# A change to a kernel

A Trainium2 kernel in raw Bass for eight cores. Each change is traced through the code before it is run; then its result is given, and at the end why.

## The inputs

From the reference program:

~~~python
D_MODEL = 1024
BATCH = 1
SEQ = 512
DEPTH = 2
N_HEADS = 16
D_NOPE = 64
D_V = 64
D_CQ = 256
D_CKV = 128
IDX_HEADS = 8
IDX_DIM = 64
TOPK_MAX = 256
Q_BLOCK = 128
W_IN_COLS = D_CQ + D_CKV + IDX_DIM + IDX_HEADS
CONV_WIDTH = 31
D_FF = 4 * D_MODEL
NUM_BUCKETS = 32
MAX_EXACT = 16
MAX_DISTANCE = 128
EPS = 1e-6
N_ATTN_LAYERS = (DEPTH + 1) // 2
N_CONV_LAYERS = DEPTH // 2
kernel_name = "dsa_conformer_interleaved_hybrid"
_drawn_inputs = setup_inputs
def setup_inputs(seed: int = 0) -> dict:
    key = jax.random.key(seed)
    ks = iter(jax.random.split(key, 32))
    nrm = lambda shape, scale: jax.random.normal(next(ks), shape, jnp.float32) * scale
    gain = lambda shape: 1.0 + 0.05 * jax.random.normal(next(ks), shape, jnp.float32)
    nA, nB, D = N_ATTN_LAYERS, N_CONV_LAYERS, D_MODEL
    return {
        "x": nrm((BATCH, SEQ, D), 1.0),
        "norm_mix": gain((DEPTH, D)),
        "norm_mlp": gain((DEPTH, D)),
        "norm_final": gain((D,)),
        "rel_bias": nrm((NUM_BUCKETS, N_HEADS), 0.5),
        "attn_w_in": nrm((nA, D, W_IN_COLS), D ** -0.5),
        "attn_q_norm": gain((nA, D_CQ)),
        "attn_kv_norm": gain((nA, D_CKV)),
        "attn_kidx_norm": gain((nA, IDX_DIM)),
        "attn_w_qidx": nrm((nA, D_CQ, IDX_HEADS * IDX_DIM), D_CQ ** -0.5),
        "attn_w_uq": nrm((nA, D_CQ, N_HEADS * D_NOPE), D_CQ ** -0.5),
        "attn_w_uk": nrm((nA, D_CKV, N_HEADS, D_NOPE), D_CKV ** -0.5),
        "attn_w_uv": nrm((nA, D_CKV, N_HEADS, D_V), D_CKV ** -0.5),
        "attn_w_o": nrm((nA, N_HEADS * D_V, D), (N_HEADS * D_V) ** -0.5),
        "conv_w_pw1": nrm((nB, D, 2 * D), D ** -0.5),
        "conv_b_pw1": nrm((nB, 2 * D), 0.02),
        "conv_w_dw": nrm((nB, CONV_WIDTH, D), CONV_WIDTH ** -0.5),
        "conv_b_dw": nrm((nB, D), 0.02),
        "conv_ln_g": gain((nB, D)),
        "conv_ln_b": nrm((nB, D), 0.02),
        "conv_w_pw2": nrm((nB, D, D), D ** -0.5),
        "conv_b_pw2": nrm((nB, D), 0.02),
        "mlp_w_up": nrm((DEPTH, D, D_FF), D ** -0.5),
        "mlp_w_down": nrm((DEPTH, D_FF, D), D_FF ** -0.5),
    }
def setup_inputs(seed=0):
    import zlib
    import numpy as np
    out = dict(_drawn_inputs(seed))
    spreads = {}
    factors = {'attn_kv_norm': 3.133,
     'conv_b_pw1': 6.557,
     'conv_b_dw': 3.889,
     'conv_ln_b': 7.811,
     'conv_b_pw2': 4.455,
     'conv_ln_g': 3.833}
    for name, (base, spread) in spreads.items():
        noise = np.random.default_rng([zlib.crc32(name.encode()), seed]).standard_normal(out[name].shape)
        drawn = base * np.exp(spread * noise) if base else spread * noise
        out[name] = __import__('jax').numpy.asarray(drawn.astype(out[name].dtype))
    for name, factor in factors.items():
        out[name] = (out[name] * factor).astype(out[name].dtype)
    return out
~~~

## The kernel

This version passes the check below. Parts that the changes do not touch are left out, as marked.

~~~python
from contextlib import ExitStack
import concourse.bass as bass
from concourse import mybir
from concourse.alu_op_type import AluOpType as ALU
F32 = mybir.dt.float32
ACT = mybir.ActivationFunctionType
AXIS = mybir.AxisListType
CORES = 8
P = 128
SEQ, D, D_FF = 512, 1024, 4096
KT = D // P
HEADS, D_HEAD = 16, 64
# ... lines 13 to 21 left out
OWN = SEQ // CORES
HALO = 32
ROWS = OWN + HALO
KB = SEQ // P
NEAR = SEQ - ROWS - MAX_DISTANCE
BAND = SEQ - NEAR
REV = ROWS - 1 + BAND
# ... lines 29 to 47 stand in the diff
BATCH = 4
TAP_GROUPS, FIRST_SUMMED = 4, 2
SCALAR_BATCHES = ((1, 3, 5, 7), (1, 3, 5, 7), (1, 3), (1, 3, 7))
VECTOR_BATCHES = (((0,), (2,), (4,), (6,)), ((0,), (2,), (4,), (6,)), ((0, 2), (4, 6), (5, 7)), ((0, 2), (4, 5, 6)))
SUM_ORDER = {2: ("v0", "s0", "v1", "s1", "v2"), 3: ("s0", "v0", "s1", "s2", "v1")}
SCALAR_DONE = [sum(len(b) for b in SCALAR_BATCHES[:g]) for g in range(TAP_GROUPS)]
# ... lines 54 to 56 left out
TAP_STEPS = 11
# ... lines 58 to 60 left out
def program(nc, keys_t, own_t, own_x, causal, vectors, w_in, rel_bias, buckets, w_qidx, w_uq, w_uk, w_uv, b_pw1,
# ... lines 62 to 64 left out
    with ctx:
        def sb(name, shape, dt=F32):
            return ctx.enter_context(nc.sbuf_tensor(name, shape, dt))
        def sem(name):
            return ctx.enter_context(nc.semaphore(name))
        ring = sb("ring", [P, RING, CHUNK])
        attn_b = sb("attn_b", [P, 4096])
        sa = sb("sa", [P, 4096])
        sc = sb("sc", [P, 5120])
        x = sb("x", [ROWS, D])
# ... lines 75 to 81 stand in the diff
            return ap.rearrange("p (k n) -> p k n", n=n)
        attn_a = ring[:, EARLY:RING, :].rearrange("p c n -> p (c n)")
        band = tiles(attn_a[0:ROWS, 0:HEADS * BAND], BAND)
        ckv = tiles(attn_a[:, 3584:4096], P)
        lg = tiles(attn_a[0:ROWS, 4096:4096 + HEADS * SEQ], SEQ)
# ... lines 87 to 94 left out
        relu_s = tiles(sa[0:ROWS, 2624:3648], SEQ)
        score = sc[0:ROWS, 0:512]
        pT, oT, o = tiles(sc[:, 1536:2304], KB * ROWS), tiles(sc[:, 3840:4608], ROWS), tiles(sc[0:ROWS, 512:768], P)
        caus = sc[0:ROWS, 4608:5120]
        sqk, ssum = tiles(sc[:, 0:1024], SEQ), sc[:, 1024:1536]
# ... lines 100 to 108 stand in the diff
        act_taps, tap_sums, dve_taps = ([attn_b[:, 512 * i:512 * i + 512].rearrange("p (m j n) -> p m j n", m=2, n=OWN)
                                         for i in r] for r in (range(4), range(4, 6), range(6, 8)))
        extra_taps = sc[:, 1792:2304].rearrange("p (m j n) -> p m j n", m=2, n=OWN)
# ... lines 112 to 121 stand in the diff
        wsc = small[0:ROWS, 40:48]
        m8 = small[0:ROWS, 48:56]
        rmax, nmax, sums, rsum = (small[0:ROWS, 56 + 16 * i:72 + 16 * i] for i in range(4))
        ms, rr = [small[0:ROWS, 120 + i:121 + i] for i in range(4)], [small[0:ROWS, 124 + i:125 + i] for i in range(4)]
        ms3 = [small[0:OWN, 222 + i:223 + i] for i in range(2)]
        mean = small[:, 128:192]
        inv, root, step = (sc[:, 1536 + OWN * i:1536 + OWN * i + OWN] for i in range(3))
# ... lines 129 to 150 stand in the diff
        x_in = [sem(f"x_in{i}") for i in range(len(X_PARTS))]
        ring_in = [sem(f"ring_in{i}") for i in range(RING)]
        def col(v, k=0):
            return vec[:, v + k:v + k + 1]
        def at(c):
# ... lines 156 to 163 stand in the diff
            return ps[:, 4 + g, :].rearrange("p (m j n) -> p m j n", m=2, n=OWN)
        def in_batch(b):
            return min(BATCH, TAPS - BATCH * b)
        def slot_free(sp, c):
            if c >= RING:
                sp.wait_ge(used, c - RING + 1)
# ... lines 170 to 178 left out
        def _(sp):
            sp.dma_start(vec[:, :], vectors).then_inc(vec_in, 16)
            for i, (first, end) in enumerate(X_PARTS):
                sp.dma_start(xkT[:, first:end, :], keys_t[:, first:end, :]).then_inc(x_in[i], 16)
                sp.dma_start(win[:, first:end, :], w_in[:, first:end, :]).then_inc(x_in[i], 16)
# ... lines 184 to 191 left out
            sp.wait_ge(rev_rdy, 1)
# ... lines 193 to 196 left out
            for c in range(CHUNKS):
                slot_free(sp, c)
                sp.dma_start(at(c), weights[c]).then_inc(ring_in[c % RING], 16)
                if c == C_MLP0 + 12:
                    sp.wait_ge(x_rdy, 2)
                    sp.dma_start(bp1.rearrange("p k n -> p (k n)"), b_pw1.to_broadcast([ROWS, 2 * D])).then_inc(bias_in, 16)
                    sp.dma_start(bp2, b_pw2.to_broadcast([OWN, D])).then_inc(bias_in, 16)
                    sp.dma_start(nfin, norm_final.to_broadcast([OWN, D])).then_inc(nfin_in, 16)
            sp.wait_ge(y_rdy, 2)
            sp.dma_start(out, y).then_inc(out_done, 16)
            sp.wait_ge(out_done, 16)
        @block.gpsimd
        def _(pool):
            pool.memset(ident[:, :], 0.0).then_inc(const_rdy, 1)
            pool.memset(ones[:, :], 1.0).then_inc(const_rdy, 1)
            pool.wait_ge(const_rdy, 2)
# ... lines 213 to 235 left out
        def _(act):
# ... lines 237 to 272 left out
            act.activation(ckvT, ps[:, 6, :], ACT.Copy, scale=col(V_KVN)).then_inc(kT_rdy, 1)
            act.wait_ge(qi_mm, 1)
            act.activation(qiT.rearrange("p k n -> p (k n)"), ps[:, 4, 0:4 * ROWS], ACT.Copy).then_inc(qi_rdy, 1)
# ... lines 276 to 279 left out
            for h in range(IDX_HEADS):
# ... lines 281 to 283 left out
                act.activation(relu_s[:, h % 2, :], ps[0:ROWS, 3 + h % 2, :], ACT.Relu).then_inc(sc_relu, 1)
            queries(0)
            queries(1)
            def take_values(*parts):
                for n in parts:
                    act.wait_ge(val_mm, n + 1)
                    act.activation(val[:, n // 2, 512 * (n % 2):512 * (n % 2) + 512], ps[:, 3 - n % 2, :],
                                   ACT.Copy).then_inc(val_rdy, 1)
            take_values(0, 1)
            latents = qlT.rearrange("p (g m e) n -> p g e m n", m=4, e=2)
            for n in range(4):
                act.wait_ge(ql_mm, n + 1)
                act.activation(latents[:, n % 2, n // 2], tiles(ps[:, (1, 4, 5, 0)[n], 0:4 * ROWS], ROWS),
                               ACT.Copy).then_inc(ql_rdy, 1)
            take_values(2, 3)
            load_table(ACT.Exp)
            for h in range(HEADS):
# ... lines 301 to 303 left out
                act.activation(lg[:, h, :], ps[0:ROWS, 6 + h % 2, :], ACT.Copy).then_inc(lg_rdy, 1)
            for t in range(HEADS + 5):
# ... lines 306 to 310 left out
                if 0 <= h < HEADS:
# ... lines 312 to 314 left out
                    act.activation(pT[:, h % 2, :], ps[:, h % 2, 0:KB * ROWS], ACT.Copy).then_inc(pt_rdy, 1)
                if t % 2 == 0 and t >= 6:
                    pair = (t - 6) // 2
                    act.wait_ge(ot_mm, pair + 1)
                    act.activation(oT[:, pair, :], ps[:, 4 + pair % 2, 0:ROWS], ACT.Copy).then_inc(ot_rdy, 1)
            def norm_stat(n, rows):
                act.wait_ge(x_rdy, 2 * n + 2)
# ... lines 322 to 363 stand in the diff
                act.wait_ge(ag_rdy, g + 1)
                act.activation(ag[:, g % 2, 256:512], ag[:, g % 2, 256:512], ACT.Sigmoid).then_inc(sig_rdy, 1)
            def multiply_taps(g, number):
                b = SCALAR_BATCHES[g][number]
                if g > FIRST_SUMMED:
                    if number < len(SCALAR_BATCHES[g - 1]):
                        act.wait_ge(batch_summed, summed(g - 1, f"s{number}"))
                elif g:
                    act.wait_ge(tap, tap_added(g - 1, number))
                for m in range(2):
                    for i in range(BATCH * b, BATCH * b + in_batch(b)):
                        w = col(V_DW, TAPS * (2 * g + m) + i)
                        first = number == i - BATCH * b == 0
# ... lines 377 to 380 left out
            def take_gated(g):
                act.wait_ge(ut_mm, g + 1)
                half = tiles(ps[:, 2 + g % 2, 0:2 * ROWS], ROWS)
                two = slice(2 * g, 2 * g + 2)
                act.activation(uT[:, two, 0:OWN], half[:, :, 0:OWN], ACT.Copy).then_inc(ut_rdy, 1)
                act.activation(uT[:, two, OWN:ROWS], half[:, :, OWN:ROWS], ACT.Copy, scale=col(V_HALO)).then_inc(ut_rdy, 1)
            take_gated(0)
            for g in range(4):
                act.wait_ge(ut_rdy, 2 * g + 2)
# ... lines 390 to 395 left out
            for half in range(2):
                t = slice(HALF * OWN * half, HALF * OWN * (half + 1))
                act.wait_ge(dev_rdy, half + 1)
                act.activation(dsq[:, t], dev[:, t], ACT.Square, scale=D ** -0.5).then_inc(dsq_rdy, 1)
# ... lines 400 to 402 left out
            for k in range(KT):
                t = slice(OWN * k, OWN * k + OWN)
                act.wait_ge(z_rdy, k // HALF + 1)
                act.activation(sz[:, t], z[:, t], ACT.Silu, scale=col(V_LNG, k), bias=col(V_LNB, k)).then_inc(silu_rdy, 1)
# ... lines 407 to 409 left out
            for half in range(2):
                t = slice(512 * half, 512 * half + 512)
                act.wait_ge(x_rdy, 7 + half)
                act.activation(last_squares[:, half, :], x[0:OWN, t], ACT.Square, scale=D ** -0.5,
                               accum_out=ms3[half]).then_inc(ss_rdy, 1)
            square_root(root10[0:OWN, 0:1], inv10[0:OWN, 0:1])
            act.wait_ge(rr_rdy, 4)
            act.activation(y[:, 512:1024], y[:, 512:1024], ACT.Copy, scale=rr[3][0:OWN, :]).then_inc(y_rdy, 1)
        @block.vector
        def _(dve):
            links = [0]
            def link(ins):
                links[0] += 1
                ins.then_inc(chain, 1)
                dve.wait_ge(chain, links[0])
            roots = [0]
            def inverse_root(dst, v, i, y, t):
# ... lines 427 to 432 left out
                return dve.tensor_tensor(dst, y, t, ALU.mult)
            def row_inverse_root(dst, mean_square, rows):
                v = v10[0:rows, 0:1]
                link(dve.tensor_scalar(v, mean_square, EPS, None, ALU.add))
                return inverse_root(dst, v, inv10[0:rows, 0:1], root10[0:rows, 0:1], step10[0:rows, 0:1])
# ... lines 438 to 448 stand in the diff
                dve.tensor_scalar(win[:, k, :], win[:, k, :], col(V_MIX0, k), None, ALU.mult).then_inc(win_rdy, 1)
            dve.wait_ge(own_stat, 1)
            dve.wait_ge(ones_rdy, 3)
            dve.tensor_scalar(v10[0:ROWS, 9:10], sso, EPS, None, ALU.add)
            dve.tensor_scalar(v5[0:ROWS, 4:5], sso, EPS, None, ALU.add)
            dve.wait_ge(ss_mm, 1)
            link(dve.tensor_scalar(v5[:, 0:4], ps[:, 5, 0:4], EPS, None, ALU.add))
            dve.wait_ge(stat_rdy, 2 * KB)
            dve.wait_ge(own_stat, 2)
# ... lines 458 to 466 left out
            dve.wait_ge(rev_mm, 1)
            dve.tensor_copy(revs, ps[0:HEADS, 7, 0:REV]).then_inc(rev_rdy, 1)
            dve.wait_ge(cqT_mm, 1)
            for n in range(2):
                dve.tensor_scalar(cqT[:, n, :], ps[:, 5, 128 * n:128 * n + ROWS], col(V_QN, n), None, ALU.mult).then_inc(
                    cqT_rdy, 1)
            for b in range(KB):
                dve.wait_ge(ckv_rdy, b + 1)
                dve.tensor_scalar(tiles(kid[:, b, :], IDX_DIM), ps[:, b, D_CKV:KV_COLS].unsqueeze(1).to_broadcast([P, 2, IDX_DIM]),
                                  r10[:, 4 + b:5 + b], None, ALU.mult).then_inc(kid_rdy, 1)
            dve.wait_ge(kT_mm, 2)
            dve.tensor_scalar(kidT, ps[:, 7, :], col(V_KIN), None, ALU.mult).then_inc(kT_rdy, 1)
            dve.wait_ge(caus_in, 16)
            dve.wait_ge(cq_rdy, 2)
            for h in range(IDX_HEADS):
# ... lines 482 to 484 left out
                dve.scalar_tensor_tensor(score, relu_s[:, h % 2, :], wsc[:, h:h + 1], score if h else caus, ALU.mult,
                                         ALU.add).then_inc(sc_acc, 1)
# ... lines 487 to 492 left out
            dve.tensor_scalar(score, score, TAKEN, MASKED, ALU.not_equal, ALU.mult).then_inc(mask_rdy, 1)
            dve.wait_ge(mask_rdy, 1)
            dve.tensor_tensor(score, score, caus, ALU.add).then_inc(mask_rdy, 1)
            dve.wait_ge(mask_rdy, 2)
            for t in range(HEADS + 4):
                if t < HEADS:
# ... lines 499 to 502 left out
                    dve.tensor_scalar(nmax[:, t:t + 1], rmax[:, t:t + 1], -1.0, None, ALU.mult).then_inc(nm_rdy, 1)
                if t % 2 == 1 and t >= 5:
                    pair = (t - 5) // 2
                    two = slice(2 * pair, 2 * pair + 2)
                    dve.wait_ge(ex_rdy, 2 * pair + 2)
                    dve.reciprocal(rsum[:, two], sums[:, two]).then_inc(rc_rdy, 1)
                    dve.wait_ge(rc_rdy, pair + 1)
                    dve.wait_ge(pv_mm, 2 * pair + 2)
                    if pair >= 2:
# ... lines 512 to 521 stand in the diff
                    four = slice(4 * half, 4 * half + 4)
                    dve.tensor_tensor(dst[:, four, :], tiles(ps[:, 2 + half, 0:4 * rows], rows),
# ... lines 524 to 557 stand in the diff
            dve.wait_ge(rr_rdy, 2)
            dve.wait_ge(bias_in, 32)
            def gates(g):
                dve.wait_ge(used, C_PW1 + 2 * g + 2)
                if g >= 2:
                    dve.wait_ge(u_rdy, g - 1)
                dve.scalar_tensor_tensor(ag[:, g % 2, :], ps[0:ROWS, g % 2, :], rr[1], bp1[:, g, :], ALU.mult,
                                         ALU.add).then_inc(ag_rdy, 1)
# ... lines 566 to 571 left out
            def convolve(g):
                sums, first = tap_sums[g % 2], TAP_STEPS * g
                def multiply(number, dst):
                    dve.tensor_tensor(dst, *windows(g, VECTOR_BATCHES[g][number][0]), ALU.mult).then_inc(tap, 1)
                def add(products, after):
                    dve.wait_ge(tap, first + after)
                    n = products.shape[2]
                    dve.tensor_tensor(sums[:, :, 0:n, :], sums[:, :, 0:n, :], products, ALU.add).then_inc(tap, 1)
# ... lines 580 to 582 left out
                dve.wait_ge(ut_rdy, 2 * g + 2)
# ... lines 584 to 588 left out
                dve.wait_ge(tap, first + 5)
# ... lines 590 to 596 left out
                dve.wait_ge(tap, first + TAP_STEPS)
                dve.tensor_reduce(tiles(conv, OWN)[:, 2 * g:2 * g + 2, :], sums.rearrange("p m j n -> p m n j"), AXIS.X,
                                  ALU.add).then_inc(conv_rdy, 1)
            def take_sums(g):
                dve.wait_ge(batch_summed, summed(g, SUM_ORDER[g][-1]))
                dve.tensor_reduce(tiles(conv, OWN)[:, 2 * g:2 * g + 2, :], batch_sums(g).rearrange("p m j n -> p m n j"), AXIS.X,
                                  ALU.add).then_inc(conv_rdy, 1)
            def multiply_for_sums(g):
                dve.wait_ge(ut_rdy, 2 * g + 2)
# ... lines 606 to 632 left out
            dve.wait_ge(mean_mm, 1)
            link(dve.tensor_scalar(mean, ps[:, 4, 0:OWN], 1.0 / D, None, ALU.mult))
            for half in range(2):
                t = slice(HALF * OWN * half, HALF * OWN * (half + 1))
                dve.tensor_tensor(tiles(dev[:, t], OWN), tiles(conv[:, t], OWN), over(mean, HALF), ALU.subtract).then_inc(
                    dev_rdy, 1)
            dve.wait_ge(var_mm, 1)
            link(dve.tensor_reduce(variance, ps[:, 5, 0:HALF * OWN].rearrange("p (k n) -> p n k", n=OWN), AXIS.X, ALU.add))
            link(dve.tensor_scalar(variance, variance, EPS, None, ALU.add))
            link(inverse_root(rstd, variance, inv, root, step))
            for half in range(2):
                t = slice(HALF * OWN * half, HALF * OWN * (half + 1))
# ... lines 645 to 666 stand in the diff
                t = slice(512 * half, 512 * half + 512)
                dve.wait_ge(x_rdy, 7 + half)
                last = dve.tensor_tensor(y[:, t], x[0:OWN, t], nfin[:, t], ALU.mult)
            link(last)
            dve.wait_ge(ss_rdy, 5)
            link(dve.tensor_tensor(ms3[0], ms3[0], ms3[1], ALU.add))
            row_inverse_root(rr[3][0:OWN, :], ms3[0], OWN).then_inc(rr_rdy, 1)
            dve.wait_ge(rr_rdy, 4)
            dve.tensor_scalar(y[:, 0:512], y[:, 0:512], rr[3][0:OWN, :], None, ALU.mult).then_inc(y_rdy, 1)
        @block.tensor
        def _(pe):
# ... lines 678 to 680 left out
            pe.wait_ge(const_rdy, 3)
            keep_clock("first inputs", 6)
            for k in range(KT + 1):
                if k < KT:
                    pe.wait_ge(win_rdy, k + 1)
                    for b in range(KB):
                        last = pe.matmul(ps[:, b, 0:KV_COLS], xkT[:, k, P * b:P * b + P], win[:, k, 0:KV_COLS], start=k == 0,
                                         stop=k == KT - 1)
                        if k == KT - 1:
                            last.then_inc(kv_mm, 1)
# ... lines 691 to 695 left out
            last.then_inc(own_mm, 1)
            pe.wait_ge(rel_in, 32)
            pe.matmul(ps[0:HEADS, 7, 0:REV], relb, onehot, start=True, stop=True).then_inc(rev_mm, 1)
            pe.wait_ge(ssum_add, KT)
            for b in range(KB):
                last = pe.matmul(ps[:, 5, b:b + 1], ssum[:, P * b:P * b + P], ones[:, 0:1], start=True, stop=True)
            last.then_inc(ss_mm, 1)
# ... lines 703 to 708 left out
            pe.wait_ge(ckv_rdy, KB)
# ... lines 710 to 765 left out
            def values(h):
                pair, e = h // 2, h % 2
                pe.wait_ge(pt_rdy, h + 1)
                if e == 0 and pair >= 2:
                    pe.wait_ge(o_rdy, pair - 1)
                for k in range(KB):
# ... lines 772 to 787 stand in the diff
                if t == 2:
                    keep_clock("first probabilities", 5)
                if t < HEADS:
                    pe.wait_ge(ex_rdy, t + 1)
                    if t >= 2:
# ... lines 793 to 799 left out
                if t % 2 == 0 and 4 <= t < HEADS + 4:
                    pair = (t - 4) // 2
                    pe.wait_ge(o_rdy, pair + 1)
                    if pair >= 2:
                        pe.wait_ge(ot_rdy, pair - 1)
                    pe.transpose(ps[:, 4 + pair % 2, 0:ROWS], o[:, pair % 2, :], ident[0:ROWS, 0:ROWS]).then_inc(ot_mm, 1)
                if t % 2 == 0 and t >= 6:
                    out_product((t - 6) // 2)
            def transposed_rows(n, rows):
                for half in range(2):
                    pe.wait_ge(x_rdy, 2 * n + half + 1)
                    for t in range(4):
                        k = 4 * half + t
# ... lines 813 to 869 stand in the diff
                for j in range(GROUPS):
                    if j + 2 < GROUPS:
                        up(j + 2)
                    if j + 1 < GROUPS:
                        by_feature(j + 1)
# ... lines 875 to 886 stand in the diff
                if g >= 2:
                    pe.wait_ge(ut_rdy, 2 * g - 2)
                for t in range(2):
                    last = pe.transpose(ps[:, 2 + g % 2, ROWS * t:ROWS * t + ROWS], u[:, g % 2, P * t:P * t + P],
                                        ident[0:ROWS, 0:ROWS])
                last.then_inc(ut_mm, 1)
# ... lines 893 to 898 left out
            for g in range(4):
                if g >= 2:
                    pe.wait_ge(ag_rdy, g - 1)
                for part in range(2):
                    c = C_PW1 + 2 * g + part
                    if g == 0:
                        pe.wait_ge(xg_rdy, 3 + part)
# ... lines 906 to 912 left out
                    last.then_inc(used, 1)
            def sum_batch(g, name):
# ... lines 915 to 921 left out
                first, last = (summed(g, SUM_ORDER[g][i]) for i in (0, -1))
# ... lines 923 to 933 left out
            mean_sums(3).then_inc(mean_mm, 1)
            keep_clock("deviations", 0)
            for half in range(2):
                pe.wait_ge(dsq_rdy, half + 1)
                last = pe.matmul(ps[:, 5, 0:HALF * OWN], ones[:, :], dsq[:, HALF * OWN * half:HALF * OWN * (half + 1)],
# ... lines 939 to 949 stand in the diff
def kernel(**inputs):
    import math as _math
    import numpy as _np
    import concourse.bacc as _bacc
    from concourse import mybir as _mybir
    from concourse.bass_utils import run_bass_kernel_spmd as _run
    a = {name: _np.asarray(v) for name, v in inputs.items()}
    def by_partition(w):
        return _np.ascontiguousarray(w.reshape(-1, P, w.shape[-1]).transpose(1, 0, 2))
# ... lines 959 to 971 stand in the diff
        return order
    pw1 = a["conv_w_pw1"][0].reshape(D, 2, 4, 256).transpose(2, 0, 1, 3).reshape(4, D, 512)
# ... lines 974 to 980 stand in the diff
    c_q, c_kv, k_idx, w_idx = _np.split(w_in, [D_CQ, D_CQ + D_CKV, D_CQ + D_CKV + IDX_DIM], axis=1)
    vectors = [cols(a["norm_mix"][0]), cols(a["norm_mlp"][0]), cols(a["norm_mix"][1]), cols(a["norm_mlp"][1]),
               cols(a["attn_q_norm"][0]), cols(a["conv_b_dw"][0]), cols(a["conv_ln_g"][0]), cols(a["conv_ln_b"][0]),
               a["conv_w_dw"][0][::-1].T.reshape(KT, P, TAPS).transpose(1, 0, 2).reshape(P, KT * TAPS),
               cols(a["attn_kv_norm"][0]), _np.concatenate([a["attn_kidx_norm"][0]] * 2)[:, None]]
# ... lines 986 to 1000 left out
    xs = a["x"][0]
    rows, slots = _np.arange(ROWS), _np.arange(SEQ)
    maps = []
    for core in range(CORES):
# ... lines 1005 to 1007 left out
        own = _np.ascontiguousarray(keys[::-1][:ROWS])
        token = newest - SEQ + 1 + slots
        visible = (slots[None, :] <= SEQ - 1 - rows[:, None]) & (token[None, :] >= 0)
        halo = _np.full((P, 1), 1.0 if core else 0.0, _np.float32)
# ... lines 1012 to 1022 left out
~~~

## The check

Each version is built for the chip and then run in the instruction-level simulator with its race detector on. The run must end, and the outputs must be finite and agree with the reference within bounds. A version can fail by a data race, a semaphore race, a deadlock, NaN or inf, wrong values, a read of memory that it has not written, or a refusal by the build. The simulator fills memory that was never written with NaN and refuses most reads of bytes that still belong to an earlier tile.

## Change 1, to the kernel above

~~~diff
--- before.py
+++ after.py
@@ -29,19 +29,19 @@
 X_PARTS = ((0, 1), (1, 2), (2, 4), (4, 6), (6, 8))
 X_PART = tuple(i for i, (first, end) in enumerate(X_PARTS) for _ in range(first, end))
 CHUNK = 2048
-FF = 512
+FF = 1024
 GROUPS = D_FF // FF
 C_WO, C_MLP0 = 0, 4
-C_PW1 = C_MLP0 + 4 * GROUPS
+C_PW1 = C_MLP0 + 8 * GROUPS
 C_PW2 = C_PW1 + 8
 C_MLP1 = C_PW2 + 4
-CHUNKS = C_MLP1 + 4 * GROUPS
+CHUNKS = C_MLP1 + 8 * GROUPS
 RING, EARLY = 18, 10
 def mlp_chunk(layer, kind, j):
     first = (C_MLP0, C_MLP1)[layer]
     if kind == "up":
-        return first + (2 * j if j < 2 else 4 * j - 4)
-    return first + min(4 * j + 6, 4 * GROUPS - 2 * (GROUPS - j))
+        return first + (4 * j if j < 2 else 8 * j - 4)
+    return first + min(8 * j + 8, 8 * GROUPS - 4 * (GROUPS - j))
 V_MIX0, V_MLP0, V_MIX1, V_MLP1, V_QN, V_BDW, V_LNG, V_LNB, V_DW = 0, 8, 16, 24, 32, 34, 42, 50, 58
 V_KVN = V_DW + KT * TAPS
 V_KIN, V_HALO, V_ALL = V_KVN + 1, V_KVN + 2, V_KVN + 3
@@ -75,7 +75,6 @@
         vec = sb("vec", [P, V_ALL])
         ident = sb("ident", [P, P])
         ones = sb("ones", [P, P])
-        fold_own, fold_halo = sb("fold_own", [P, OWN]), sb("fold_halo", [P, OWN])
         small = sb("small", [P, 240])
         ps = ctx.enter_context(nc.psum_tensor("ps", [P, 8, 512], F32))
         def tiles(ap, n):
@@ -100,9 +99,9 @@
         junk = sc[:, 2304:3328]
         relb, onehot, revs = sc[0:NB, 3328:3344], sc[0:NB, 3344:3344 + REV], sc[0:HEADS, 3840:3840 + REV]
         bp1, bp2, nfin = tiles(sa[0:ROWS, 0:2048], 512), sa[0:OWN, 2048:3072], sa[0:OWN, 3072:4096]
-        up_sum, up_part = tiles(sc[0:ROWS, 0:1024], FF), tiles(attn_b[0:ROWS, 0:1024], FF)
-        relu_h, hT0 = attn_b[:, 1024:1408], [tiles(attn_b[:, 1408 + 384 * b:1792 + 384 * b], ROWS) for b in range(2)]
-        own_parts, halo_parts = tiles(attn_b[:, 0:1024], FF), tiles(attn_b[:, 2176:3200], FF)
+        relu_own, relu_halo = tiles(attn_b[:, 0:1024], 512), tiles(attn_b[:, 1024:1536], 256)
+        hid_own = [attn_b[:, 1536 + 512 * b:2048 + 512 * b] for b in range(2)]
+        hid_halo = [attn_b[:, 2560 + 256 * b:2816 + 256 * b] for b in range(2)]
         xg = tiles(sc[:, 1024:1792], ROWS)
         h3T, ag, u = tiles(sc[:, 1792:2560], ROWS), tiles(sc[0:ROWS, 2560:3584], 512), tiles(sc[0:ROWS, 3584:4096], 256)
         uT, conv, dev, dsq = tiles(sc[:, 4096:4864], ROWS), sc[:, 0:512], sc[:, 512:1024], sc[:, 1024:1536]
@@ -112,10 +111,8 @@
         vec_taps = {2: (*tap_sums, dve_taps[0]), 3: (dve_taps[1], act_taps[3])}
         further_taps = {2: dve_taps[1], 3: extra_taps}
         z, sz, squares = sc[:, 2560:3072], sc[:, 3072:3584], sc[:, 2560:3584]
-        up_sum1, up_part1 = tiles(sc[0:OWN, 0:1024], FF), tiles(attn_b[0:OWN, 0:1024], FF)
-        relu_h1, hT1 = attn_b[:, 1024:1280], [tiles(sc[:, 1024 + 256 * b:1280 + 256 * b], OWN) for b in range(2)]
         x3g = tiles(sc[:, 1536:2048], OWN)
-        last_squares = tiles(sc[0:OWN, 0:1024], FF)
+        last_squares = tiles(sc[0:OWN, 0:1024], 512)
         y = sc[0:OWN, 3584:4608]
         v5, ms9, v10, r10 = small[:, 0:5], small[:, 5:14], small[:, 14:24], small[:, 24:34]
         sso = small[0:ROWS, 34:35]
@@ -129,22 +126,22 @@
         inv10, root10, step10 = (small[:, 192 + 10 * i:202 + 10 * i] for i in range(3))
         variance, rstd = sc[:, 1728:1792], sc[:, 4608:4672]
         (vec_in, own_in, xo_in, rel_in, caus_in, wq_in, wu_in, rev_out, band_in, bias_in, out_done, const_rdy,
-         fold_rdy, win_rdy, sqk_rdy, ssum_add, ss_mm, rev_mm, rev_rdy, kv_mm, own_mm, stat_rdy, own_stat, ckv_rdy,
+         win_rdy, sqk_rdy, ssum_add, ss_mm, rev_mm, rev_rdy, kv_mm, own_mm, stat_rdy, own_stat, ckv_rdy,
          kid_rdy, cq_rdy, kT_mm, kT_rdy, cqT_mm, cqT_rdy, qi_mm, qi_rdy, qh_mm, qh_rdy, sc_mm, sc_relu, sc_acc, taken,
          mask_rdy, ql_mm, ql_rdy, lg_mm, lg_rdy, bias_added, lgd_rdy, nm_rdy, ex_rdy, rc_rdy, pt_mm, pt_rdy, pv_mm,
-         o_rdy, ot_mm, ot_rdy, x_rdy, ss_rdy, rr_rdy, used, xt_mm, xg_rdy, part_rdy, sum_rdy, hrelu_rdy, hid_rdy, ht_mm,
-         own_part, halo_part, fold_mm, chain, ag_rdy, sig_rdy, u_rdy, ut_mm, ut_rdy, tap, mean_mm, dev_rdy, dsq_rdy,
+         o_rdy, ot_mm, ot_rdy, x_rdy, ss_rdy, rr_rdy, used, xt_mm, xg_rdy, relu_rdy, hid_rdy, ht_mm,
+         halo_mm, chain, ag_rdy, sig_rdy, u_rdy, ut_mm, ut_rdy, tap, mean_mm, dev_rdy, dsq_rdy,
          var_mm, z_rdy, silu_rdy, bp2_add, table_rdy, act_taps_rdy, conv_rdy, val_mm, val_rdy, inv_rdy, root_rdy,
          ones_rdy, y_rdy, nfin_in, batch_summed, vec_taps_rdy) = (
             sem(name) for name in (
                 "vec_in", "own_in", "xo_in", "rel_in", "caus_in", "wq_in", "wu_in", "rev_out", "band_in", "bias_in",
-                "out_done", "const_rdy", "fold_rdy", "win_rdy", "sqk_rdy", "ssum_add", "ss_mm", "rev_mm", "rev_rdy",
+                "out_done", "const_rdy", "win_rdy", "sqk_rdy", "ssum_add", "ss_mm", "rev_mm", "rev_rdy",
                 "kv_mm", "own_mm", "stat_rdy", "own_stat", "ckv_rdy", "kid_rdy", "cq_rdy", "kT_mm", "kT_rdy",
                 "cqT_mm", "cqT_rdy", "qi_mm", "qi_rdy", "qh_mm", "qh_rdy", "sc_mm", "sc_relu", "sc_acc", "taken",
                 "mask_rdy", "ql_mm", "ql_rdy", "lg_mm", "lg_rdy", "bias_added", "lgd_rdy", "nm_rdy", "ex_rdy",
                 "rc_rdy", "pt_mm", "pt_rdy", "pv_mm", "o_rdy", "ot_mm", "ot_rdy", "x_rdy", "ss_rdy", "rr_rdy",
-                "used", "xt_mm", "xg_rdy", "part_rdy", "sum_rdy", "hrelu_rdy", "hid_rdy", "ht_mm", "own_part",
-                "halo_part", "fold_mm", "chain", "ag_rdy", "sig_rdy", "u_rdy", "ut_mm", "ut_rdy", "tap", "mean_mm",
+                "used", "xt_mm", "xg_rdy", "relu_rdy", "hid_rdy", "ht_mm",
+                "halo_mm", "chain", "ag_rdy", "sig_rdy", "u_rdy", "ut_mm", "ut_rdy", "tap", "mean_mm",
                 "dev_rdy", "dsq_rdy", "var_mm", "z_rdy", "silu_rdy", "bp2_add", "table_rdy", "act_taps_rdy",
                 "conv_rdy", "val_mm", "val_rdy", "inv_rdy", "root_rdy", "ones_rdy", "y_rdy", "nfin_in",
                 "batch_summed", "vec_taps_rdy"))
@@ -156,8 +153,10 @@
             return ring[:, c % RING, :]
         def chunk_wait(engine, c):
             engine.wait_ge(ring_in[c % RING], 16 * (c // RING + 1))
-        def product_wait(engine, layer, kind, j, chunks=2):
-            engine.wait_ge(used, mlp_chunk(layer, kind, j) + chunks)
+        def product_wait(engine, layer, kind, j):
+            engine.wait_ge(used, mlp_chunk(layer, kind, j) + 4)
+        def own_half(half):
+            return ps[OWN * half:OWN * half + OWN, 6, :]
         def tap_added(g, number):
             return TAP_STEPS * g + (3, 7, 9, 11)[number]
         def batch_sums(g):
@@ -322,42 +321,34 @@
                 act.activation(squares[0:rows, :] if n else junk[0:rows, :], x[0:rows, :], ACT.Square, scale=D ** -0.5,
                                accum_out=ms[n][0:rows, :]).then_inc(ss_rdy, 1)
             def mlp(layer):
-                part, relu, hidden = (up_part1, relu_h1, hT1) if layer else (up_part, relu_h, hT0)
-                def take_parts(j):
+                def take_rows(j):
                     n, b = GROUPS * layer + j, j % 2
                     product_wait(act, layer, "up", j)
                     if j >= 2:
-                        act.wait_ge(sum_rdy, n - 1)
-                    last = act.activation(part[0:OWN, b, :], ps[OWN:P, b, :], ACT.Copy)
+                        act.wait_ge(ht_mm, n - 1)
+                    last = act.activation(relu_own[:, b, :], ps[:, b, :], ACT.Relu)
                     if not layer:
-                        last = act.activation(part[OWN:ROWS, b, :], ps[HALO:2 * HALO, 2 + b, :], ACT.Copy)
-                    last.then_inc(part_rdy, 1)
+                        last = act.activation(relu_halo[:, b, :], ps[:, 2 + b, 0:256], ACT.Relu)
+                    last.then_inc(relu_rdy, 1)
                 def take_hidden(j):
                     n, b = GROUPS * layer + j, j % 2
                     act.wait_ge(ht_mm, n + 1)
-                    if j:
-                        act.wait_ge(hid_rdy, n)
-                    if layer:
-                        act.activation(relu, ps[:, 2 + b, 0:4 * OWN], ACT.Relu).then_inc(hrelu_rdy, 1)
-                    else:
-                        act.activation(relu, ps[:, b, 0:4 * ROWS], ACT.Relu).then_inc(hrelu_rdy, 1)
                     if j >= 2:
                         product_wait(act, layer, "down", j - 2)
-                    act.wait_ge(hrelu_rdy, n + 1)
-                    act.activation(hidden[b].rearrange("p k n -> p (k n)"), relu, ACT.Square).then_inc(hid_rdy, 1)
-                take_parts(0)
-                take_parts(1)
+                    last = act.activation(hid_own[b], ps[:, 5, :], ACT.Square)
+                    if not layer:
+                        last = act.activation(hid_halo[b], ps[:, 7, 0:256], ACT.Square)
+                    last.then_inc(hid_rdy, 1)
+                take_rows(0)
+                take_rows(1)
                 take_hidden(0)
                 for j in range(GROUPS):
                     if j + 2 < GROUPS:
-                        take_parts(j + 2)
+                        take_rows(j + 2)
                     if j + 1 < GROUPS:
                         take_hidden(j + 1)
             norm_stat(0, ROWS)
             mlp(0)
-            for half in range(2):
-                product_wait(act, 0, "down", GROUPS - 1, half + 1)
-                act.activation(own_parts[:, half, :], ps[:, 6 + half, :], ACT.Copy).then_inc(own_part, 1)
             norm_stat(1, ROWS)
             square_root(root10[0:ROWS, 0:1], inv10[0:ROWS, 0:1])
             def gate(g):
@@ -438,11 +429,6 @@
             dve.memset(v10[:, 9:10], 1.0).then_inc(ones_rdy, 1)
             dve.memset(ms9[:, 8:9], 1.0).then_inc(ones_rdy, 1)
             dve.memset(v5[:, 4:5], 1.0).then_inc(ones_rdy, 1)
-            dve.wait_ge(const_rdy, 3)
-            dve.memset(fold_halo[:, HALO:OWN], 0.0).then_inc(fold_rdy, 1)
-            dve.tensor_tensor(fold_own[:, :], ident[:, 0:OWN], ident[:, OWN:P], ALU.add).then_inc(fold_rdy, 1)
-            dve.wait_ge(fold_rdy, 2)
-            dve.tensor_tensor(fold_halo[:, 0:HALO], fold_own[:, 0:HALO], fold_own[:, HALO:OWN], ALU.add).then_inc(fold_rdy, 1)
             dve.wait_ge(vec_in, 16)
             for k in range(KT):
                 dve.wait_ge(x_in[X_PART[k]], 32)
@@ -512,10 +498,14 @@
                         dve.wait_ge(ot_mm, pair - 1)
                     dve.tensor_tensor(tiles(o[:, pair % 2, :], D_HEAD), tiles(ps[0:ROWS, 2 + pair % 2, 0:P], D_HEAD),
                                       rsum[:, two].unsqueeze(2).to_broadcast([ROWS, 2, D_HEAD]), ALU.mult).then_inc(o_rdy, 1)
+            dve.wait_ge(halo_mm, 1)
+            for q in range(4):
+                t = slice(256 * q, 256 * q + 256)
+                dve.tensor_tensor(x[OWN:ROWS, t], ps[HALO * q:HALO * q + HALO, 7, 0:256], x[OWN:ROWS, t], ALU.add)
             dve.wait_ge(used, C_MLP0)
             for half in range(2):
                 t = slice(512 * half, 512 * half + 512)
-                dve.tensor_tensor(x[:, t], ps[0:ROWS, 6 + half, :], x[:, t], ALU.add).then_inc(x_rdy, 1)
+                dve.tensor_tensor(x[0:OWN, t], own_half(half), x[0:OWN, t], ALU.add).then_inc(x_rdy, 1)
             def scaled_tiles(n, dst, rows, gain):
                 for half in range(2):
                     dve.wait_ge(xt_mm, 2 * n + half + 1)
@@ -524,34 +514,20 @@
                                       vec[:, gain + 4 * half:gain + 4 * half + 4].unsqueeze(2).to_broadcast([P, 4, rows]),
                                       ALU.mult).then_inc(xg_rdy, 1)
             scaled_tiles(0, xg, ROWS, V_MLP0)
-            def mlp(layer):
-                total, part = (up_sum1, up_part1) if layer else (up_sum, up_part)
-                def take_sums_of(j):
-                    n, b = GROUPS * layer + j, j % 2
-                    dve.wait_ge(part_rdy, n + 1)
-                    if j >= 2:
-                        dve.wait_ge(ht_mm, n - 1)
-                    last = dve.tensor_tensor(total[0:OWN, b, :], ps[0:OWN, b, :], part[0:OWN, b, :], ALU.add)
-                    if not layer:
-                        halo = total[OWN:ROWS, b, :]
-                        link(dve.tensor_tensor(halo, ps[0:HALO, 2 + b, :], part[OWN:ROWS, b, :], ALU.add))
-                        link(dve.tensor_tensor(halo, ps[2 * HALO:3 * HALO, 2 + b, :], halo, ALU.add))
-                        last = dve.tensor_tensor(halo, ps[3 * HALO:P, 2 + b, :], halo, ALU.add)
-                    last.then_inc(sum_rdy, 1)
-                for j in range(GROUPS):
-                    take_sums_of(j)
             dve.wait_ge(ss_rdy, 1)
             link(dve.tensor_scalar(ms[0], ms[0], EPS, None, ALU.add))
             dve.reciprocal(rr[0], ms[0]).then_inc(rr_rdy, 1)
-            mlp(0)
             dve.wait_ge(rr_rdy, 1)
-            for half in range(2):
-                product_wait(dve, 0, "down", GROUPS - 1, half + 1)
-                dve.tensor_copy(halo_parts[:, half, :], ps[:, 4 + half, :]).then_inc(halo_part, 1)
+            dve.wait_ge(halo_mm, 2)
+            for q in range(4):
+                t = slice(256 * q, 256 * q + 256)
+                dve.scalar_tensor_tensor(x[OWN:ROWS, t], ps[HALO * q:HALO * q + HALO, 4, 0:256], rr[0][OWN:ROWS, :],
+                                         x[OWN:ROWS, t], ALU.mult, ALU.add)
+            product_wait(dve, 0, "down", GROUPS - 1)
             for half in range(2):
                 t = slice(512 * half, 512 * half + 512)
-                dve.wait_ge(fold_mm, half + 1)
-                dve.scalar_tensor_tensor(x[:, t], ps[0:ROWS, half, :], rr[0], x[:, t], ALU.mult, ALU.add).then_inc(x_rdy, 1)
+                dve.scalar_tensor_tensor(x[0:OWN, t], own_half(half), rr[0][0:OWN, :], x[0:OWN, t], ALU.mult,
+                                         ALU.add).then_inc(x_rdy, 1)
             scaled_tiles(1, h3T, ROWS, V_MIX1)
             dve.wait_ge(ss_rdy, 2)
             row_inverse_root(rr[1], ms[1], ROWS).then_inc(rr_rdy, 1)
@@ -645,22 +621,19 @@
                 zt = tiles(z[:, t], OWN)
                 dve.tensor_tensor(zt, tiles(dev[:, t], OWN), over(rstd, HALF), ALU.mult).then_inc(z_rdy, 1)
             dve.wait_ge(bp2_add, 1)
+            dve.wait_ge(used, C_MLP1)
             for half in range(2):
                 t = slice(512 * half, 512 * half + 512)
-                dve.wait_ge(used, C_PW2 + 3 + half)
-                link(dve.tensor_tensor(x[0:OWN, t], ps[0:OWN, 6 + half, :], x[0:OWN, t], ALU.add))
-                dve.tensor_tensor(x[0:OWN, t], ps[OWN:P, 6 + half, :], x[0:OWN, t], ALU.add).then_inc(x_rdy, 1)
+                dve.tensor_tensor(x[0:OWN, t], own_half(half), x[0:OWN, t], ALU.add).then_inc(x_rdy, 1)
             scaled_tiles(2, x3g, OWN, V_MLP1)
             dve.wait_ge(ss_rdy, 3)
             link(dve.tensor_scalar(ms[2][0:OWN, :], ms[2][0:OWN, :], EPS, None, ALU.add))
             dve.reciprocal(rr[2][0:OWN, :], ms[2][0:OWN, :]).then_inc(rr_rdy, 1)
-            mlp(1)
             dve.wait_ge(rr_rdy, 3)
+            product_wait(dve, 1, "down", GROUPS - 1)
             for half in range(2):
                 t = slice(512 * half, 512 * half + 512)
-                product_wait(dve, 1, "down", GROUPS - 1, half + 1)
-                link(dve.scalar_tensor_tensor(x[0:OWN, t], ps[0:OWN, 6 + half, :], rr[2][0:OWN, :], x[0:OWN, t], ALU.mult, ALU.add))
-                dve.scalar_tensor_tensor(x[0:OWN, t], ps[OWN:P, 6 + half, :], rr[2][0:OWN, :], x[0:OWN, t], ALU.mult,
+                dve.scalar_tensor_tensor(x[0:OWN, t], own_half(half), rr[2][0:OWN, :], x[0:OWN, t], ALU.mult,
                                          ALU.add).then_inc(x_rdy, 1)
             dve.wait_ge(nfin_in, 16)
             for half in range(2):
@@ -772,16 +745,30 @@
                     last = pe.matmul(ps[0:ROWS, 2 + pair % 2, D_HEAD * e:D_HEAD * e + D_HEAD], pT[:, e, ROWS * k:ROWS * k + ROWS],
                                      val[:, k, D_HEAD * h:D_HEAD * h + D_HEAD], start=k == 0, stop=k == KB - 1)
                 last.then_inc(pv_mm, 1)
+            def own_product(side, w, bank, first, last):
+                n = w.shape[1] // 2
+                for half in range(2):
+                    mm = pe.matmul(ps[OWN * half:OWN * half + OWN, bank, 0:n], side, w[:, n * half:n * half + n],
+                                   start=first, stop=last)
+                return mm
+            def halo_product(side, w, bank, first, last):
+                n = w.shape[1] // 4
+                for q in range(4):
+                    mm = pe.matmul(ps[HALO * q:HALO * q + HALO, bank, 0:n], side, w[:, n * q:n * q + n], start=first, stop=last)
+                return mm
             def out_product(pair):
                 c = C_WO + pair // 2
                 pe.wait_ge(ot_rdy, pair + 1)
                 chunk_wait(pe, c)
-                for half in range(2):
-                    first = 1024 * (pair % 2) + 512 * half
-                    last = pe.matmul(ps[0:ROWS, 6 + half, :], oT[:, pair, :], at(c)[:, first:first + 512], start=pair == 0,
-                                     stop=pair == KT - 1)
+                w, first, last = tiles(at(c), D)[:, pair % 2, :], pair == 0, pair == KT - 1
                 if pair % 2:
-                    last.then_inc(used, 1)
+                    mm = halo_product(oT[:, pair, OWN:ROWS], w, 7, first, last)
+                    if last:
+                        mm.then_inc(halo_mm, 1)
+                    own_product(oT[:, pair, 0:OWN], w, 6, first, last).then_inc(used, 1)
+                else:
+                    own_product(oT[:, pair, 0:OWN], w, 6, first, last)
+                    halo_product(oT[:, pair, OWN:ROWS], w, 7, first, last)
             pe.wait_ge(val_rdy, 2 * KB)
             keep_clock("exponentials", 5)
             for t in range(HEADS + 5):
@@ -813,57 +800,62 @@
                         last = pe.transpose(ps[:, 2 + half, rows * t:rows * t + rows], x[0:rows, P * k:P * k + P],
                                             ident[0:rows, 0:rows])
                     last.then_inc(xt_mm, 1)
-            def own_products(c, sides, bank, first, last):
-                for pair in range(2):
-                    for e in range(2):
-                        t = 2 * pair + e
-                        mm = pe.matmul(ps[OWN * e:OWN * e + OWN, bank, :], sides[t][:, 0:OWN], at(c)[:, FF * t:FF * t + FF],
-                                       start=first and pair == 0, stop=last and pair == 1)
-                return mm
-            def halo_products(c, sides, bank, first, last):
-                for t in range(4):
-                    mm = pe.matmul(ps[HALO * t:HALO * t + HALO, bank, :], sides[t][:, OWN:ROWS], at(c)[:, FF * t:FF * t + FF],
-                                   start=first, stop=last)
-                return mm
-            def product(c, sides, own_bank, halo_bank, first, last):
+            def product(c, own, halo, own_bank, halo_bank, first, last):
                 chunk_wait(pe, c)
-                if halo_bank is None:
-                    mm = own_products(c, sides, own_bank, first, last)
+                w = tiles(at(c), D)
+                def own_rows():
+                    own_product(own[0], w[:, 0, :], own_bank, first, False)
+                    return own_product(own[1], w[:, 1, :], own_bank, False, last)
+                def halo_rows():
+                    halo_product(halo[0], w[:, 0, :], halo_bank, first, False)
+                    return halo_product(halo[1], w[:, 1, :], halo_bank, False, last)
+                if halo is None:
+                    mm = own_rows()
                 elif c % 2:
-                    halo_products(c, sides, halo_bank, first, last)
-                    mm = own_products(c, sides, own_bank, first, last)
+                    mm = halo_rows()
+                    if last and own_bank == 6:
+                        mm.then_inc(halo_mm, 1)
+                    mm = own_rows()
                 else:
-                    own_products(c, sides, own_bank, first, last)
-                    mm = halo_products(c, sides, halo_bank, first, last)
+                    own_rows()
+                    mm = halo_rows()
                 mm.then_inc(used, 1)
             def mlp(layer):
-                rows = OWN if layer else ROWS
-                xs, hidden, total = (x3g, hT1, up_sum1) if layer else (xg, hT0, up_sum)
+                xs = x3g if layer else xg
                 def up(j):
                     n = GROUPS * layer + j
                     if j >= 2:
-                        pe.wait_ge(sum_rdy, n - 1)
-                        if not layer:
-                            pe.wait_ge(hrelu_rdy, n - 1)
-                    for part in range(2):
-                        if j == 0:
-                            pe.wait_ge(xg_rdy, 4 * layer + part + 1)
-                        product(mlp_chunk(layer, "up", j) + part, [xs[:, 4 * part + t, :] for t in range(4)], j % 2,
-                                None if layer else 2 + j % 2, part == 0, part == 1)
+                        pe.wait_ge(relu_rdy, n - 1)
+                    for part in range(4):
+                        if j == 0 and part % 2 == 0:
+                            pe.wait_ge(xg_rdy, 4 * layer + part // 2 + 1)
+                        two = [xs[:, 2 * part + i, :] for i in range(2)]
+                        product(mlp_chunk(layer, "up", j) + part, [t[:, 0:OWN] for t in two],
+                                None if layer else [t[:, OWN:ROWS] for t in two], j % 2, 2 + j % 2, part == 0, part == 3)
                 def by_feature(j):
                     n, b = GROUPS * layer + j, j % 2
-                    pe.wait_ge(sum_rdy, n + 1)
-                    if layer and j >= 2:
-                        pe.wait_ge(hrelu_rdy, n - 1)
+                    pe.wait_ge(relu_rdy, n + 1)
+                    if j:
+                        pe.wait_ge(hid_rdy, n)
                     for t in range(4):
-                        last = pe.transpose(ps[:, 2 + b if layer else b, rows * t:rows * t + rows],
-                                            total[:, b, P * t:P * t + P], ident[0:rows, 0:rows])
+                        last = pe.transpose(ps[:, 5, P * t:P * t + P], relu_own[:, b, P * t:P * t + P], ident[:, :])
+                    if not layer:
+                        for t in range(2):
+                            last = pe.transpose(ps[:, 7, P * t:P * t + P], relu_halo[:, b, P * t:P * t + P], ident[:, :])
                     last.then_inc(ht_mm, 1)
+                def own_side(j, f):
+                    first = P * (f % 4) + OWN * (f // 4)
+                    return hid_own[j % 2][:, first:first + OWN]
+                def halo_side(j, f):
+                    first = P * (f % 2) + HALO * (f // 2)
+                    return hid_halo[j % 2][:, first:first + HALO]
                 def down(j):
                     pe.wait_ge(hid_rdy, GROUPS * layer + j + 1)
-                    for half in range(2):
-                        product(mlp_chunk(layer, "down", j) + half, [hidden[j % 2][:, t, :] for t in range(4)], 6 + half,
-                                None if layer else 4 + half, j == 0, j == GROUPS - 1)
+                    for part in range(4):
+                        two = range(2 * part, 2 * part + 2)
+                        product(mlp_chunk(layer, "down", j) + part, [own_side(j, f) for f in two],
+                                None if layer else [halo_side(j, f) for f in two], 6, 4, j == 0 and part == 0,
+                                j == GROUPS - 1 and part == 3)
                 up(0)
                 up(1)
                 by_feature(0)
@@ -875,12 +867,6 @@
                     down(j)
             transposed_rows(0, ROWS)
             mlp(0)
-            pe.wait_ge(fold_rdy, 3)
-            for half in range(2):
-                pe.wait_ge(own_part, half + 1)
-                pe.matmul(ps[0:OWN, half, :], fold_own[:, :], own_parts[:, half, :], start=True, stop=True)
-                pe.wait_ge(halo_part, half + 1)
-                pe.matmul(ps[OWN:P, half, :], fold_halo[:, :], halo_parts[:, half, :], start=True, stop=True).then_inc(fold_mm, 1)
             transposed_rows(1, ROWS)
             def gated_tiles(g):
                 pe.wait_ge(u_rdy, g + 1)
@@ -939,11 +925,10 @@
                                  start=half == 0, stop=half == 1)
             last.then_inc(var_mm, 1)
             keep_clock("gated rows", 0)
-            for part in range(2):
-                pe.wait_ge(silu_rdy, 4 * part + 4)
-                for half in range(2):
-                    product(C_PW2 + 2 * part + half, [sz[:, OWN * k:OWN * k + OWN] for k in range(4 * part, 4 * part + 4)],
-                            6 + half, None, part == 0, part == 1)
+            for part in range(4):
+                pe.wait_ge(silu_rdy, 2 * part + 2)
+                product(C_PW2 + part, [sz[:, OWN * k:OWN * k + OWN] for k in range(2 * part, 2 * part + 2)], None, 6, None,
+                        part == 0, part == 3)
             keep_clock("second pointwise sums", 0)
             transposed_rows(2, OWN)
             mlp(1)
@@ -959,13 +944,9 @@
     def chunks(w, tiles_each):
         t = by_partition(w)
         return [t[:, i:i + tiles_each].reshape(P, CHUNK) for i in range(0, t.shape[1], tiles_each)]
-    def halves(w):
-        t = by_partition(w)
-        return [_np.ascontiguousarray(t[:, i:i + 4, 512 * h:512 * h + 512]).reshape(P, CHUNK)
-                for i in range(0, t.shape[1], 4) for h in range(2)]
     def mlp_chunks(up, down):
-        ups = [chunks(up[:, FF * j:FF * j + FF], 4) for j in range(GROUPS)]
-        downs = [halves(down[FF * j:FF * j + FF]) for j in range(GROUPS)]
+        ups = [chunks(up[:, FF * j:FF * j + FF], 2) for j in range(GROUPS)]
+        downs = [chunks(down[FF * j:FF * j + FF], 2) for j in range(GROUPS)]
         order = ups[0] + ups[1]
         for j in range(GROUPS):
             order += (ups[j + 2] if j + 2 < GROUPS else []) + downs[j]
@@ -974,7 +955,7 @@
     weights = _np.stack(
         chunks(a["attn_w_o"][0], 2) + mlp_chunks(a["mlp_w_up"][0], a["mlp_w_down"][0])
         + [c for g in range(4) for c in chunks(pw1[g], 4)]
-        + halves(a["conv_w_pw2"][0]) + mlp_chunks(a["mlp_w_up"][1], a["mlp_w_down"][1]))
+        + chunks(a["conv_w_pw2"][0], 2) + mlp_chunks(a["mlp_w_up"][1], a["mlp_w_down"][1]))
     def cols(v):
         return v.reshape(-1, P).T
     w_in = a["attn_w_in"][0]
~~~

### Trace

1. The hunks, in order.
 - Constants: `FF` 512 to 1024, so `GROUPS` = 4. `mlp_chunk` has new offsets. A layer still has 32 chunks.
 - `fold_own` and `fold_halo` are removed. `relu_own`, `relu_halo`, `hid_own` and `hid_halo` are laid in `attn_b` 0:3072.
 - Semaphores: `relu_rdy` and `halo_mm` are new; the fold, part and sum ones go.
 - `product_wait` now adds 4; `own_half` reads both halves of bank 6.
 - ACT: `take_rows` and `take_hidden` with Relu, then Square from banks 5 and 7.
 - DVE: halo adds from bank 7 (attention) and bank 4 (MLP); the summing loops go.
 - PE: `own_product`, `halo_product`, `out_product`, `product`, `by_feature` and `down` are rewritten; the fold matmuls go.
 - Host: chunks of two k-tiles by 1024 columns; `halves` goes.

2. Chunk positions. The host builds `order = ups[0] + ups[1]`, then per j `order += (ups[j + 2] if j + 2 < GROUPS else []) + downs[j]`. With four chunks per list: ups0 0-3, ups1 4-7, ups2 8-11, downs0 12-15, ups3 16-19, downs1 20-23, downs2 24-27, downs3 28-31.
 `mlp_chunk` gives up(0) = 0, up(1) = 4, up(2) = 8*2-4 = 12, up(3) = 20. It gives down(0) = min(8, 16) = 8, down(1) = min(16, 20) = 16, down(2) = 24, down(3) = 28.
 Could the old formula have the same skew? Old lists had two chunks: ups2 at 4 = 4*2-4, downs0 at 6 = 4*0+6, ups3 at 8. Those agreed. The new ones disagree: up(2) reads the chunks of downs0, down(0) reads those of ups2, and likewise up(3) and down(1). The order loop is an unchanged line, so nothing compensates.

3. PE's order of use. The loop runs `up(j + 2)`, `by_feature(j + 1)`, `down(j)`. With C_MLP0 = 4, PE takes chunks 4-11, then 16-19 (up(2)), then 12-15 (down(0)), then 24-27, then 20-23, then 28-35. The ring is therefore consumed out of order, while each `product` does `mm.then_inc(used, 1)`.

4. Does the wrong count hang ACT? `take_rows(2)` waits `used` >= 4+12+4 = 20; after up(2) it is only 16. PE goes on: `by_feature(1)` needs `relu_rdy` 2 and `hid_rdy` 1, both given before, and down(0) needs `hid_rdy` 1. It brings `used` to 20.
 Next, up(3) needs `relu_rdy` 2 and takes `used` to 24; `by_feature(2)` needs `relu_rdy` 3 (given at 20) and `hid_rdy` 2 from `take_hidden(1)`, whose `ht_mm` 2 is met. down(1) gives 28, which `take_rows(3)` wants. The last groups have true positions. No deadlock.

5. What SP does with `used`. `slot_free`: `if c >= RING: sp.wait_ge(used, c - RING + 1)`, RING = 18. Chunk 30 goes to slot 30 % 18 = 12 and waits `used` >= 13.
 Before up(2) `used` is 4 + 8 = 12. The first product of up(2), on chunk 16, makes it 13. SP may then issue `sp.dma_start(at(c), weights[c])` for chunk 30 into slot 12. PE has not read chunk 12: down(0) is still to come, and reads `at(12)`, the same slot. Chunks 31, 32 and 33 against slots 13, 14 and 15 become free at 14, 15 and 16, also during up(2).
 Is there another order? PE's guard in down(0) is `chunk_wait(pe, 12)`, `ring_in[12]` >= 16, which chunk 12's own load already met; it does not hold chunk 30 off, nor wait for it at 32. Loads for chunks 18-29 may be queued ahead, but queue position is no order against PE: the Trainium skill's DMA page makes only the full completion increment of a transfer an ordering point. SP's other printed wait in the chunk loop, `x_rdy` 2 at `C_MLP0 + 12`, belongs to chunk 16 and is met before the MLP. The write of slot 12 and PE's read of it are thus unordered.
 The same recurs: chunk 38 into slot 2 needs `used` 21, reached in up(3), while down(1) has yet to read chunk 20 in slot 2.

6. The same place as a semaphore matter: PE's wait for 16 on `ring_in[12]` is not ordered with chunk 30's increment to 32 either. The memory write precedes the increment of that DMA, since the increment lands only after the data.

7. Attention output. Bank 6: two matmuls at partitions 0:64 and 64:128; bank 7: four at 32q, N = 256. Does one `start` clear another group's bits? The PSUM page puts the zero region at the bank times the quadrants written; these outputs lie in different quadrants, so no.
 Pair 7 is odd: halo first, `halo_mm` = 1, then bank 6. DVE reads bank 7 while PE writes bank 6: different banks, no collision.

8. DVE halo adds: `x[OWN:ROWS, t]` starts at partition 64, the PSUM input at 32q. Only one tensor input is in PSUM and only one in SBUF, so the two-SBUF-input hazard does not arise. `rr[0][OWN:ROWS, :]` starts at 64, like x. In the MLP pass, `halo_mm` 2 follows PE work that waited on `x_rdy`, so the earlier x values are ordered.
 `halo_mm` 2 needs an odd c at the last down part: 4+28+3 = 35, odd. That holds.

9. MLP banks. Up uses 0/1 and 2/3; `relu_rdy` n-1 guards their reuse. The transposes use 5 and 7, and `by_feature(j)` waits `hid_rdy` n, so ACT has read them. Down uses 6 and 4. Bank 7's attention reads precede `xg_rdy` in DVE's queue, and up(0) waits on `xg_rdy`. Clear.
 `relu_own` is rewritten after `ht_mm` n-1. `hid_own` for j = 2 waits 4+8+4 = 16 although down(0) truly ends at 20, but ACT has already waited 28 in `take_rows(3)`. Clear.

10. Feature mapping. Own row-half 0 carries features 0:512, half 1 512:1024. After the transpose, columns P*t + OWN*half match `own_side`: f % 4 and f // 4. Halo likewise: f % 2 and f // 2. Right. Second pointwise: parts 0-3 with `silu_rdy` 2, 4, 6, 8, and `used` >= C_MLP1 afterwards. Fine.

11. Weighing. The new banks, row splits and DVE operands close. `mlp_chunk` does not match the host order. That certainly swaps weights of up(2)/down(0) and up(3)/down(1), giving wrong values at the end if the run finished. Before the comparison, the out-of-order use lets SP refill slots 12-15 with no order against PE's read. The race detector should meet this during the first MLP, so a data race is the forecast, with wrong values behind it.

Verdict before the run: it fails with a data race (chance of passing: 3 in 100).

### Result

The version failed with a data race.

~~~text
RaceCondition: Single-core race (core 0)
READ(ring) without proper synchronization with prior op WRITE(ring) that updates ring_in12 to 32, but this READ only waited on ring_in12 >= 16. The prior op is SDMA packets on HWDGE queue of SP (qSPDynamicHW) engines 0,1,2,3,4,5,6,7,8,9,10,11,12,13,14,15 (#53 on engine 0).
Prior Instruction I-131 :  SP DMACopy wait:S[used]>=13 out=[dt.float32@ring_set+24576:[[36864, 128], [1, 2048]]] in=[dt.float32@weights_set+7864320:[[2048, 128], [1, 2048]]] queue=qSPDynamicHW mode=Copy oob_is_err=True cce_op=AluOpType.bypass single_packet=False ant_dge_precooked=True  update:S[ring_in12]+=16
Current Instruction I-1904 :  PE Matmult wait:S[ring_in12]>=16 out=[dt.float32@ps_set+3072:[[4096, 64], [1, 512]]] in=[dt.float32@ring_set+24576:[[36864, 128], [1, 512]], dt.float32@attn_b_set+1536:[[4096, 128], [1, 64]]] start_tensor_calc=True stop_tensor_calc=False tile_size=(128, 64) tile_position=(0, 0) 
~~~

## Trying a fix

Steps 2 and 5 found this. Chunk 30's load (`S[used]>=13`, `ring_in12` to 32) is the prior write; down(0)'s product on chunk 12, waiting for 16, is the current read. `mlp_chunk` must return the host's positions: up(2), up(3) at 8, 16; down(0), down(1) at 12, 20.

~~~diff
--- before.py
+++ after.py
@@ -41,6 +41,6 @@
     first = (C_MLP0, C_MLP1)[layer]
     if kind == "up":
-        return first + (4 * j if j < 2 else 8 * j - 4)
-    return first + min(8 * j + 8, 8 * GROUPS - 4 * (GROUPS - j))
+        return first + (4 * j if j < 2 else 8 * j - 8)
+    return first + min(8 * j + 12, 8 * GROUPS - 4 * (GROUPS - j))
 V_MIX0, V_MLP0, V_MIX1, V_MLP1, V_QN, V_BDW, V_LNG, V_LNB, V_DW = 0, 8, 16, 24, 32, 34, 42, 50, 58
 V_KVN = V_DW + KT * TAPS
~~~

The formulas now give up 0, 4, 8, 16 and down 12, 20, 24, 28, equal to the host list and to PE's order in both layers. Each increment of `used` then names the chunk just read, so chunk 30 waits for chunk 12's last product. ACT's waits become 16 for up(2) and 20 for down(0), both reached without a cycle. The risk left is a hidden fault in the new banks or operands. Chance of passing: 88 in 100.

The patched version passed the check.

The pass confirms that the new positions agree with the host's list and with PE's order, and the outputs agree with the reference, so weights and ring slots are right in both layers; the patched version was not run on a chip. The patch cures the fault, adds no wait and gives up nothing of the change. The other place to mend was the host's `order` loop, if PE's calls moved with it.

## Why change 1 failed

The deciding rule is in the code: `slot_free` counts finished products and does not ask which chunk was read, so, with the wait at `c - RING + 1`, the slots that are refilled are safe only if PE uses their chunks in load order. Before the change the offsets matched the host's order, which made the same line sound. A chip would be harmed too: nothing orders the overwrite, and even without it the swapped chunks multiply wrong weights (not run).

The trace in hindsight. Steps 2, 3 and 5 decided it and hold: offsets against the host's list, PE's resulting order, then a load freed too early by the count. The races at slots 13-15 and at slot 2 are likely, since the failing run stopped at the first pair. The swapped weights, ranked second, follow from the code but were not seen in a run; the patched version has neither fault. Its pass also agrees, in the simulator, with the closures in steps 7 to 10, except that step 9's counts for `hid_own` belong to the unpatched positions, which no run carried that far. The absence of a hang in step 4 fits the message, though that run stopped at `down(0)`.

To carry over. When a change regroups streamed weights, list the host's chunk order beside the positions the kernel computes, for every group. Where chunk c is loaded after c - RING + 1 finished products, those products must include chunk c - RING. So every chunk whose slot is refilled must be used in load order; the last RING chunks, which nothing overwrites, are not bound by this.
